# A change to a kernel

A Trainium2 kernel in Tile. Each change is traced through the code before it is run; then its result is given, and at the end why.

## The inputs

From the reference program:

~~~python
D_MODEL = 1024
BATCH = 1
SEQ = 2048
DEPTH = 1
MEM_LEN = 256
HEAD_DIM = 64
CHUNK = 128
A_GROUPS = 4
A_WIDTH = D_MODEL // 2
A_GROUP_W = A_WIDTH // A_GROUPS
SWA_HEADS = 4
SWA_KV_HEADS = 2
SWA_WIDTH = SWA_HEADS * HEAD_DIM
SWA_KV_WIDTH = SWA_KV_HEADS * HEAD_DIM
WINDOW = 128
MEM_HEADS = 4
MEM_WIDTH = MEM_HEADS * HEAD_DIM
MIX_WIDTH = A_WIDTH + SWA_WIDTH + MEM_WIDTH
IN_WIDTH = 2 * A_WIDTH + SWA_WIDTH + 2 * SWA_KV_WIDTH + MEM_WIDTH + MIX_WIDTH
N_BUCKETS = 32
MAX_DISTANCE = 128
EPS = 1e-6
NEG = -1e30
kernel_name = "hymba_gmlp_swa_sink_memxattn_layer"
_drawn_inputs = setup_inputs
def setup_inputs(seed: int = 0) -> dict:
    key = jax.random.key(seed)
    ks = jax.random.split(key, 16)
    f32 = jnp.float32
    x = jax.random.normal(ks[0], (BATCH, SEQ, D_MODEL), f32)
    mem = jax.random.normal(ks[1], (BATCH, MEM_LEN, D_MODEL), f32)
    pre_norm_g = 1.0 + 0.05 * jax.random.normal(ks[2], (DEPTH, D_MODEL), f32)
    post_norm_g = 1.0 + 0.05 * jax.random.normal(ks[3], (DEPTH, D_MODEL), f32)
    mem_norm_g = 1.0 + 0.05 * jax.random.normal(ks[4], (DEPTH, D_MODEL), f32)
    w_in = jax.random.normal(ks[5], (DEPTH, D_MODEL, IN_WIDTH), f32) * D_MODEL ** -0.5
    w_mem_kv = jax.random.normal(ks[6], (DEPTH, D_MODEL, 2 * MEM_WIDTH), f32) * D_MODEL ** -0.5
    v_norm_g = 1.0 + 0.05 * jax.random.normal(ks[7], (DEPTH, A_WIDTH), f32)
    v_norm_b = 0.02 * jax.random.normal(ks[8], (DEPTH, A_WIDTH), f32)
    w_spatial = jax.random.normal(ks[9], (DEPTH, A_GROUPS, CHUNK, CHUNK), f32) * CHUNK ** -0.5
    b_spatial = 1.0 + 0.1 * jax.random.normal(ks[10], (DEPTH, A_GROUPS, CHUNK), f32)
    attn_sinks = 0.5 * jax.random.normal(ks[11], (DEPTH, SWA_HEADS), f32)
    rel_bias = 0.5 * jax.random.normal(ks[12], (N_BUCKETS, SWA_HEADS), f32)
    w_out = jax.random.normal(ks[13], (DEPTH, MIX_WIDTH, D_MODEL), f32) * MIX_WIDTH ** -0.5
    return {"x": x, "mem": mem, "pre_norm_g": pre_norm_g, "post_norm_g": post_norm_g,
            "mem_norm_g": mem_norm_g, "w_in": w_in, "w_mem_kv": w_mem_kv,
            "v_norm_g": v_norm_g, "v_norm_b": v_norm_b, "w_spatial": w_spatial,
            "b_spatial": b_spatial, "attn_sinks": attn_sinks, "rel_bias": rel_bias,
            "w_out": w_out}
def setup_inputs(seed=0):
    import zlib
    import numpy as np
    out = dict(_drawn_inputs(seed))
    spreads = {}
    factors = {'mem_norm_g': 8.0,
     'v_norm_g': 16.544,
     'v_norm_b': 42.891,
     'attn_sinks': 64.0,
     'b_spatial': 5.411,
     'rel_bias': 8.0}
    for name, (base, spread) in spreads.items():
        noise = np.random.default_rng([zlib.crc32(name.encode()), seed]).standard_normal(out[name].shape)
        drawn = base * np.exp(spread * noise) if base else spread * noise
        out[name] = __import__('jax').numpy.asarray(drawn.astype(out[name].dtype))
    for name, factor in factors.items():
        out[name] = (out[name] * factor).astype(out[name].dtype)
    return out
~~~

## The kernel

This version passes the check below. Parts that the changes do not touch are left out, as marked.

~~~python
import math
from contextlib import ExitStack
import concourse.bass as bass
import concourse.tile as tile
from concourse import mybir
from concourse.masks import make_identity
from concourse._compat import with_exitstack
F32 = mybir.dt.float32
F32R = mybir.dt.float32r
AF = mybir.ActivationFunctionType
ALU = mybir.AluOpType
AX = mybir.AxisListType
P = 128
D = 1024
KC = D // P
SEQ = 2048
TS = 512
# ... lines 18 to 25 left out
W_OPS = ("B11", "B21", "B22", "T1", "T2", "T3", "T4")
# ... lines 27 to 56 left out
LAST_SEQ = (("T1", 0), ("B21", 0), ("T1", 1), ("B22", 0), ("B21", 1), ("T1", 2),
            ("B22", 1), ("B21", 2), ("T1", 3), ("B22", 2), ("B21", 3), ("B22", 3))
FIRST_OPS = ("B11", "T2", "T3", "T4")
# ... lines 60 to 68 left out
W_ORDER = ("B11", "T1", "B22", "T3", "T2")
LATE_OPS = ("B21", "T4")
# ... lines 71 to 112 left out
):
    nc = tc.nc
    PSUM = bass.MemoryType.PSUM
    hp = ctx.enter_context(tc.tile_pool(name="hp", bufs=1))
# ... lines 117 to 121 left out
    ps_mm = ctx.enter_context(tc.tile_pool(name="ps_mm", bufs=4, space=PSUM))
# ... lines 123 to 128 left out
    def split(hi, lo, src, lo_engine=None, urgent=False):
        a = nc.scalar.copy(hi, src)
        b = (lo_engine or nc.vector).tensor_tensor(lo, src, f32(hi), ALU.subtract)
# ... lines 132 to 147 left out
    order += [("T2", 0), ("T2", 1)]
    ready = {}
    hs = [hp.tile([P, 2, 4, TS], F32R, name=f"hs{i}") for i in range(4)]
# ... lines 151 to 157 left out
    def at_slot(i, s, k):
        return hs[i][:, s, k] if i < 4 else spare[k // 2][:, s, k % 2 * TS : k % 2 * TS + TS]
    def h(t, s, k):
        return at_slot(H_AT[t][k // 4], s, k % 4)
    def quarter(i, n):
        return hs[i][:, :, 2 * n : 2 * n + 2, :].rearrange("p s k n -> p s (k n)")
# ... lines 164 to 170 left out
    hsum_d = [{n: dram.tile([4, P, TS], F32, name=f"hd_{n}_{p}") for n in ("S1", "S3", "S4")} for p in range(2)]
# ... lines 172 to 180 left out
    def piece_of(op, g, n=1):
        src, c = {"B11": (wst[U_U : U_U + 4], 0), "B21": (wst[U_U : U_U + 4], 1), "B22": (wst[U_Z : U_Z + 4], 1),
                  "T1": (tu_d, 0), "T4": (tu_d, 1), "T3": (tz_d, 0), "T2": (tz_d, 1)}[op]
# ... lines 184 to 245 left out
    def rms_rstd(ss, n, eps, name, tag=""):
        c = ss.shape[-1]
        a = tiny.tile([P, c], F32, tag=f"rs_a{c}", name=f"rsa_{name}")
        nc.vector.tensor_scalar(a, ss, 1.0 / n, eps, ALU.mult, ALU.add)
# ... lines 250 to 252 left out
    def scale_and_shift(st, t):
        twice, apart, spread, rv = (tiny.tile([P, 16], F32, tag=f"v{n}", name=f"v{n}_{t}", bufs=2) for n in ("sum", "dif", "var", "rstd"))
        nc.vector.tensor_tensor(apart, st[:, :, 1], st[:, :, 4], ALU.subtract)
        nc.vector.scalar_tensor_tensor(spread, st[:, :, 2], P * EPS, st[:, :, 5], ALU.add, ALU.add)
        nc.vector.scalar_tensor_tensor(apart, apart, 0.25, apart, ALU.mult, ALU.mult)
        nc.vector.scalar_tensor_tensor(spread, spread, 1.0 / P, apart, ALU.mult, ALU.add)
        nc.gpsimd.tensor_tensor(rv, spread, mhalf, ALU.pow)
        nc.vector.tensor_tensor(twice, st[:, :, 1], st[:, :, 4], ALU.add)
# ... lines 261 to 291 left out
    def next_stats(t):
# ... lines 293 to 303 left out
        def rstd():
            ss = tiny.tile([P, 4], F32, tag="ss", name=f"ss_{t}")
            nc.vector.tensor_tensor(ss, parts[:, 0], parts[:, 1], ALU.add)
# ... lines 307 to 327 left out
    def first_h(xk, k):
        g = g_pre[:, k : k + 1]
        hi = h(0, 0, k)
        if k == 0:
            nc.scalar.mul(hi[:, 0:256], xk[:, 0:256], g)
            nc.vector.tensor_scalar(hi[:, 256:TS], xk[:, 256:TS], g, None, ALU.mult)
        else:
            nc.scalar.mul(hi, xk, g)
        nc.vector.scalar_tensor_tensor(h(0, 1, k), xk, g, f32(hi), ALU.mult, ALU.subtract)
    raw_x = {}
    def load_x(t, ks, tag):
# ... lines 339 to 346 left out
        step = ks[1] - ks[0]
        nc.sync.dma_start(a, xT[t, ks[0] : ks[-1] + 1 : step].rearrange("k p n -> p k n"))
# ... lines 349 to 359 left out
    def group(w, t, tag, pool=None, scaled=True, end=None):
        ps = (pool or ps_mm).tile([P, TS], F32, tag="t" if pool else "mm", name=f"g_{tag}")
        n = 0
        for k in range(KC):
            for wi, hi in ((0, 0), (0, 1), (1, 0)):
                nc.tensor.matmul(ps, w[:, wi, k * P : (k + 1) * P], h(t, hi, k),
# ... lines 366 to 371 left out
        if t == 0 and scaled:
# ... lines 373 to 396 left out
    def bias_constants():
        ad = ps_t.tile([P, 4, P], F32, tag="t", name="ad")
        nc.tensor.matmul(ad, ones, wsp, start=True, stop=True)
        for g in range(4):
            nc.vector.scalar_tensor_tensor(addend[:, g, :], ad[:, g, :], colt[:, 20 + g : 21 + g],
                                           bsp_t[:, g * P : (g + 1) * P], ALU.mult, ALU.add)
# ... lines 403 to 413 left out
    def bias_turned():
        for i in range(2):
            hs = slice(2 * i, 2 * i + 2)
            bt = ps_t.tile([P, 2, 256], F32, tag="t", name=f"bt_{i}")
            nc.tensor.matmul(bt, turn, late["rows"][:, hs, :], start=True, stop=True)
            nc.scalar.copy(bias_0[:, hs, :], bt[:, :, P:])
            nc.vector.tensor_tensor(bias[:, hs, :], bt[:, :, :P], bias_0[:, hs, :], ALU.max)
    MK = cp.tile([P, 4, 2, MEM], F32R, name="MK")
    MV = cp.tile([P, 2, 4, 2, 64], F32R, name="MV")
    def prep_memory():
# ... lines 424 to 434 left out
        mT = lambda s, k: hs[3][:, s, k // 2, k % 2 * MEM : k % 2 * MEM + MEM]
# ... lines 436 to 448 left out
    def project_memory(u):
# ... lines 450 to 452 left out
        for k in range(KC):
            for wi, hi in ((0, 0), (0, 1), (1, 0)):
                nc.tensor.matmul(ps, w[:, wi, k * P : (k + 1) * P], late["mT"](hi, k),
# ... lines 456 to 473 left out
    def turn_values(u):
# ... lines 475 to 477 left out
        hs = slice(2 * (u - 2), 2 * (u - 2) + 2)
        for i in range(2):
            r, hi = late["rstd_mem"][:, i : i + 1], MV[:, i, hs, 0, :]
            nc.scalar.mul(hi, tp[:, i], r)
            nc.vector.scalar_tensor_tensor(MV[:, i, hs, 1, :], tp[:, i], r, f32(hi), ALU.mult, ALU.subtract)
# ... lines 483 to 502 left out
    def window_unit(t, c, S, O, done):
        tag = f"b{t}_{c}"
        first = t == 0 and c == 0
# ... lines 506 to 510 left out
        for kv in range(2):
            hs = slice(2 * kv, 2 * kv + 2)
# ... lines 513 to 517 left out
            if first:
                nc.vector.scalar_tensor_tensor(Lc[:, hs, :P], lg[:, :, P:], scale, bias_0[:, hs, :], ALU.mult, ALU.add)
                continue
            nc.vector.copy_predicated(lg[:, :, P:], earlier[:, None, :].broadcast_to([P, 2, P]), lg[:, :, :P])
            nc.vector.scalar_tensor_tensor(Lc[:, hs, :P], lg[:, :, P:], scale, bias[:, hs, :], ALU.mult, ALU.add)
        nc.vector.tensor_reduce(nm, Lc[:, :, : P + 1], axis=AX.X, op=ALU.max, negate=True)
# ... lines 524 to 534 left out
        if not first:
# ... lines 536 to 542 left out
        terms = [(w, s) for s in range(2) for w in ((1,) if first else (0, 1))]
# ... lines 544 to 550 left out
        for e in range(2):
            nc.vector.tensor_tensor(O[64 * e : 64 * e + 64, :, c * P : (c + 1) * P],
                                    o[0:64, :, e * P : (e + 1) * P], oh[:, :, e * P : (e + 1) * P], ALU.add)
        done()
    pTs = {}
    def memory_unit(t, h, cc, S, O, done):
# ... lines 557 to 566 left out
        nc.vector.tensor_reduce(nm, lg, axis=AX.X, op=ALU.max, negate=True)
# ... lines 568 to 593 left out
        given["vector"] = nc.vector.tensor_tensor(O()[r0 : r0 + 64, h // 2, :], o[0:64, :], oh, ALU.add)
# ... lines 595 to 598 left out
    def silu2(ps, tag, out_tag, bufs):
        G = sp.tile([P, TS], F32, tag=out_tag, name=f"Z_{tag}", bufs=bufs)
        given["scalar"] = nc.scalar.activation(G, ps, AF.Tanh, scale=0.5)
        given["vector"] = nc.vector.scalar_tensor_tensor(G, G, 1.0, ps, ALU.add, ALU.mult)
        return G
    tick, stores_due = [0], []
    def store_later(dst, src, slots=STORE_AFTER):
# ... lines 606 to 614 left out
    def weight_operands(j):
# ... lines 616 to 630 left out
        def difference(new, a, b, at):
            r[new] = r[at]
            for c in (slice(0, 512), slice(512, D)):
                nc.vector.tensor_tensor(r[new][:, c], r[a][:, c], r[b][:, c], ALU.subtract)
        work = [[lambda: operand("B11", "11"), lambda: difference("T1", "12", "11", "11")],
                [lambda: operand("T1", "T1")],
                [lambda: operand("B22", "22"), lambda: difference("T3", "22", "12", "12")],
                [lambda: operand("T3", "T3"), lambda: difference("T2", "22", "T1", "22")],
                [lambda: operand("T2", "T2")],
                [lambda: difference("T4", "21", "T2", "21"), lambda: whole("T4")]]
# ... lines 641 to 689 left out
    def mix(t, g, vg, a):
# ... lines 691 to 693 left out
        nc.vector.scalar_tensor_tensor(a.rearrange("p (a b) -> p a b", a=4), pg, g_v[:, g : g + 1],
                                       addend[:, g, None, :].broadcast_to([P, 4, P]), ALU.mult, ALU.add)
    def set_a(p):
        t0, t1 = 2 * p, 2 * p + 1
        (a, b), (c, d) = H_AT[t0], H_AT[t1]
        places = {"B11": a, "T2": SPARE, "T3": c, "T4": d, "T1": a, "B21": b, "B22": SPARE}
# ... lines 700 to 717 left out
        def product(n, banks, first, then):
# ... lines 719 to 723 left out
            for k in range(4):
                for wi, hi in ((0, 0), (0, 1), (1, 0)):
                    nc.tensor.matmul(banks[g], w[:, wi, k * P : k * P + P], at_slot(places[op], hi, k),
                                     start=first and i == 0, stop=i == 11, skip_group_check=not first)
# ... lines 728 to 730 left out
            then(g, banks[g])
            slot()
        held = {}
# ... lines 734 to 756 left out
        def added(x, bank):
            nc.vector.tensor_tensor(x, bank, x, ALU.add)
# ... lines 759 to 768 left out
        X = [ps_mm.tile([P, TS], F32, tag="mm", name=f"X{g}_{p}") for g in range(4)]
        firsts = (keep_c1, keep_u2, keep_u3, keep_u)
        for n in range(16):
            product(n, X, n < 4, firsts[n // 4])
        Y, Z = {}, {}
        lasts = {"T1": end_z1, "B21": end_u0, "B22": end_z0}
        for n in range(16, 28):
            op, g = SEQ_A[n]
            if op == "T1":
                Y[g] = ps_mm.tile([P, TS], F32, tag="mm", name=f"Y{g}_{p}")
            if op == "B21":
                Z[g] = ps_t.tile([P, TS], F32, tag="t", name=f"Z{g}_{p}")
            product(n, Z if op == "B21" else Y, op != "B22", lasts[op])
    def h_sums(p):
# ... lines 783 to 789 left out
        def whole(name, slot, k, tag, bufs):
            r[name, k] = sp.tile([P, TS], F32, tag=tag, name=f"h{name}_{p}_{k}", bufs=bufs)
            nc.vector.tensor_tensor(r[name, k], f32(at_slot(slot, 0, k)), f32(at_slot(slot, 1, k)), ALU.add)
        def scaled(name, slot, k):
# ... lines 794 to 806 left out
        for k in range(4):
# ... lines 808 to 813 left out
            if p == 0:
                yield steps.pop(0), lambda k=k: scaled("11", a, k)
                yield steps.pop(0), lambda k=k: scaled("12", b, k)
            yield steps.pop(0), lambda k=k: combine("22", "22", "21", k, ALU.add, "S1")
            yield steps.pop(0), lambda k=k: combine("21", "11", "21", k, ALU.subtract, "S3")
            yield steps.pop(0), lambda k=k: combine("11", "22", "11", k, ALU.subtract, None)
            yield steps.pop(0), lambda k=k: combine("12", "12", "11", k, ALU.subtract, "S4")
# ... lines 821 to 824 left out
        yield from ((H_SPARE[p][n], lambda n=n: new_spare(n)) for n in range(2))
        for n, (name, slot, tags) in enumerate((("S3", c, (bcs, e, bcs, e)), ("S1", a, (G, e, G, e)),
                                                ("S4", SPARE, (xk, xk, bcs, xk)))):
# ... lines 828 to 840 left out
    jobs, stages, at = {}, {}, [0]
    def load_operand(op, i):
        for j in range(2):
# ... lines 844 to 847 left out
            nc.sync.dma_start(f32(hs[i][:, :, 2 * j : 2 * j + 2, :]), there.rearrange("p s (k n) -> p s k n", k=2))
    def add_jobs(t, pairs):
        for s, job in pairs:
            assert BASE[t] + s >= at[0], (t, s)
            jobs.setdefault(BASE[t] + s, []).append(job)
    def slot():
        tick[0] += 1
        flush_stores()
        for job in jobs.pop(at[0], []):
            job()
        for stage, f in sorted(stages.pop(at[0], []), key=lambda x: x[0]):
            f()
        at[0] += 1
    def attention(t, SB, SC, O, ZB):
# ... lines 862 to 876 left out
        def stage(first, n):
            if first:
# ... lines 879 to 892 left out
    for t in range(NT):
# ... lines 894 to 898 left out
        if t == 1:
            add_jobs(t, h_sums(0))
            add_jobs(t, [(COPY_SLOT, lambda: nc.sync.dma_start(worw_d["B21"], wst[U_O + 2 : U_O + 4]))])
# ... lines 902 to 905 left out
        if t == 3:
# ... lines 907 to 909 left out
            add_jobs(t, [(Y_WEIGHTS[0], lambda: load_operand("B11", H_AT[3][1])), (Y_WEIGHTS[1], lambda: load_operand("T3", H_AT[2][1]))])
# ... lines 911 to 922 left out
        for j in range(4):
# ... lines 924 to 929 left out
            passes = [(hi, wi, kk) for hi, wi in ((0, 0), (1, 0), (0, 1)) for kk in range(2)]
# ... lines 931 to 934 left out
            for n, (i, hi, wi, kk) in enumerate(steps):
                nc.tensor.matmul(vps[i], h(t, hi, 2 * j + kk)[:, i * P : (i + 1) * P],
                                 w[:, wi, kk * 512 : (kk + 1) * 512],
                                 start=(j == 0 and (hi, wi, kk) == passes[0]),
                                 stop=(j == 3 and (hi, wi, kk) == passes[-1]))
# ... lines 940 to 976 left out
        if t == 0:
            late["mT"] = next(prep)
        ps = group(weight_unit(U_K, t), t, f"k{t}", ps_t)
        for kv in range(2):
            src = ps[64 * kv : 64 * kv + 64, :]
            split(KK[0:64, kv, 0, P:], KK[0:64, kv, 1, P:], src)
            nc.scalar.copy(KK[64:128, kv, :, P:], f32(KK[0:64, kv, :, P:]))
        if t < NT - 1:
            nc.gpsimd.tensor_copy(carry, f32(KK[:, :, :, TS:]))
        slot()
        if t == 0:
            late["mT"] = next(prep)
        def values():
            tp = ps_t.tile([P, 4, 2, 64], F32, tag="t", name=f"svt_{t}")
            for c in range(4):
                nc.tensor.transpose(tp[:, c].rearrange("p a b -> p (a b)"), svs[:, c * P : (c + 1) * P], ident)
            split(SV[:, 1:5, :, 0, :], SV[:, 1:5, :, 1, :], tp)
        add_jobs(t, [(VALUES[t], values)])
        q0 = group(weight_unit(U_Q, t), t, f"q{t}_0", scaled=False)
        SB, SC, O, ZB = [split_heads(q0, f"q{t}_0", "S0")], [], {}, {}
        slot()
        if t == 0:
            bias_constants()
            bias_turned()
        attention(t, SB, SC, O, ZB)
        def slotted(u, tag, scaled=True):
            return group(weight_unit(u, t), t, tag, scaled=scaled)
        if t == 0:
            memory_along()
            project_memory(0)
        SB.append(split_heads(slotted(U_Q + 1, f"q{t}_1", False), f"q{t}_1", "S1"))
        slot()
        for i in range(2):
            if t == 0:
                project_memory(1 + i)
            SC.append(split_heads(slotted(U_MQ + i, f"mq{t}_{i}", False), f"mq{t}_{i}", f"S{2 + i}"))
            slot()
        if t == 0:
            project_memory(3)
        def gate_bc(i):
            ps = slotted(U_Z + 4 + i, f"z{t}_{4 + i}")
            ZB[i] = silu2(ps, f"z{t}_{4 + i}", *(("a", 3) if i > 1 else ("ZB", 2)))
            slot()
        for i in range(4):
            gate_bc(i)
        if t % 2:
            set_a(t // 2)
        assert at[0] == BASE[t] + N_SLOTS[t], (t, at)
    assert not stages and not jobs and not aside, (stages, jobs)
    tick[0] += STORE_AFTER
    T2 = [weight_unit("T2", j) for j in range(2)]
    unused = [w for w in ring if all(w is not x for x in T2)][0]
    flush_stores(True)
    phase.close()
    p2 = ctx.enter_context(tc.tile_pool(name="p2", bufs=1))
    tiny2 = ctx.enter_context(tc.tile_pool(name="tiny2", bufs=2))
    gpost_bc = p2.tile([P, D], F32, name="gpost_bc")
    mhalf2 = tiny2.tile([P, 4], F32, tag="mhalf2", name="mhalf2", bufs=1)
    nc.vector.memset(mhalf2, -0.5)
    def rows(w):
        return lambda s, k: w[:, s, k, :]
    def pieces(ws):
        return lambda s, k: ws[k // 2][:, s, (k % 2) * 512 : (k % 2) * 512 + 512]
    def slot_rows(i):
        return lambda s, k: at_slot(i, s, k)
    ctx.enter_context(tc.manual_schedule(engines={getattr(mybir.EngineType, e) for e in ("PE", "SP", "DVE", "Activation", "Pool")}))
    lo, hi = slice(0, 512), slice(512, D)
    yraw, yops, held = {}, {}, {}
    PLACES = ({"11": 0, "12": 1, "21": 2, "22": 3, "S3": 4}, {"11": 1, "12": 0, "21": 2, "22": 3, "S1": 4})
    def load_y(n, p):
        yraw[n, p] = p2.tile([P, 4, TS], F32, tag=f"y{PLACES[p][n]}", name=f"y{n}_{p}")
        src = yd[2 * p + int(n[0]) - 1, 4 * (int(n[1]) - 1) : 4 * int(n[1])]
        nc.sync.dma_start(yraw[n, p], src.rearrange("k p n -> p k n"))
    def combine(new, a, op, b, p, half, into=None):
        ks = slice(2 * half, 2 * half + 2)
        if (new, p) not in yraw:
            yraw[new, p] = yraw[into, p] if into else p2.tile([P, 4, TS], F32, tag=f"y{PLACES[p][new]}", name=f"y{new}_{p}")
        nc.vector.tensor_tensor(yraw[new, p][:, ks], yraw[a, p][:, ks], yraw[b, p][:, ks], op)
    y_halves = [p2.tile([P, 2, 2, TS], F32R, name=f"yop_{i}") for i in range(3)]
    y_halves.append(unused.rearrange("p s (k n) -> p s k n", k=2))
# ... lines 1057 to 1064 stand in the diff
        nc.scalar.copy(yops[name, p][half][:, 0], yraw[name, p][:, 2 * half : 2 * half + 2])
    def rest(name, p, half):
        w = yops[name, p][half]
        nc.vector.tensor_tensor(w[:, 1], yraw[name, p][:, 2 * half : 2 * half + 2], f32(w[:, 0]), ALU.subtract)
    def squares(o, c, ss, col):
        junk = p2.tile([P, 512], F32, tag="junk", name="junk")
        nc.scalar.activation(junk, o[:, c], AF.Square, accum_out=ss[:, col : col + 1])
    def times_g(o, c):
        nc.vector.tensor_tensor(o[:, c], o[:, c], gpost_bc[:, c], ALU.mult)
    n_xr = [0]
    def residual_load(t, m):
        if n_xr[0] % 4 == 3:
            xr = p2.tile([P, D], F32, tag="xr", name=f"xr_{t}_{m}")
        else:
            xr = raw_tile(f"xr_{t}_{m}")
        n_xr[0] += 1
        nc.sync.dma_start(xr, x[t * TS + m * P : t * TS + (m + 1) * P, :])
        held["xr", t, m] = xr
    def residual_pair(t, m, place):
        xr = p2.tile([P, 2, D], F32, tag=f"y{place}", name=f"xr_{t}_{m}")
        rows2 = x[t * TS + m * P : t * TS + (m + 2) * P]
        nc.sync.dma_start(xr, rows2.rearrange("(i p) d -> p i d", i=2))
        held["xr", t, m], held["xr", t, m + 1] = xr[:, 0], xr[:, 1]
    def first_half(ss_of, p, m, col):
        s = ss_of[p][m][:, col : col + 1]
        nc.vector.tensor_scalar(s, s, 1.0 / D, EPS, ALU.mult, ALU.add)
    def row_scale(ss, col, t, m):
        a = tiny2.tile([P, 1], F32, tag="a1", name=f"a1_{t}_{m}", bufs=4)
        nc.vector.scalar_tensor_tensor(a, ss[:, col : col + 1], 1.0 / D, ss[:, 1 - col : 2 - col], ALU.mult, ALU.add)
        r = tiny2.tile([P, 1], F32, tag="r1", name=f"r1_{t}_{m}", bufs=4)
        nc.gpsimd.tensor_tensor(r, a, mhalf2[:, 0:1], ALU.pow)
        held["r", t, m] = r
    def rows_end(o, t, m, c=slice(0, D)):
        xr = held["xr", t, m]
        held["out", t, m] = into = xr if t < 2 else o
        nc.vector.scalar_tensor_tensor(into[:, c], o[:, c], held["r", t, m], xr[:, c], ALU.mult, ALU.add)
    def rows_out(t, m, c=slice(0, D), queue=None):
        (queue or nc.sync).dma_start(out[t * TS + m * P : t * TS + (m + 1) * P, c], held["out", t, m][:, c])
    work = {}
    def at(step, f, *args):
        work.setdefault(step, []).append((f, args))
    A, B = {}, {"T2": pieces(T2), "B11": slot_rows(1), "T3": slot_rows(3)}
    def place_half(i, s, j):
        return spare[j][:, s] if i == SPARE else quarter(i, j)[:, s]
    def weights(op, i):
        B[op] = slot_rows(i)
        if op not in LATE_OPS:
            load_operand(op, i)
            return
        for j in range(2):
            nc.sync.dma_start(f32(place_half(i, 1, j)), worw_d[op][j])
    def weights_rounded(i, j):
        nc.scalar.copy(place_half(i, 0, j), f32(place_half(i, 1, j)))
    def weights_rest(i, j):
        lower = place_half(i, 1, j)
        nc.vector.tensor_tensor(lower, f32(lower), f32(place_half(i, 0, j)), ALU.subtract)
    def late_weights(op, i, s, *steps):
        at(s, weights, op, i)
        for j, step in enumerate(steps):
            at(step, weights_rounded, i, j)
            at(step, weights_rest, i, j)
    def y_split(name, p, *steps):
        for n, s in enumerate(steps):
            at(s, rounded, name, p, n)
            at(s, rest, name, p, n)
    def y_sum(new, a, op, b, p, into, *steps):
        for n, s in enumerate(steps):
            at(s, combine, new, a, op, b, p, n, into)
    at(0, load_y, "12", 0)
    late_weights("B21", SPARE, 0, 3, 4)
    at(0, load_y, "11", 0)
    at(0, load_y, "21", 0)
    at(1, load_y, "22", 0)
    at(1, lambda: nc.sync.dma_start(gpost_bc, gpost.broadcast_to([P, D])))
    at(4, weights, "T1", 0)
    late_weights("T4", 2, 8, 17, 18)
    at(10, weights, "B22", 1)
    y_split("12", 0, 5, 6)
    y_sum("S3", "11", ALU.subtract, "21", 0, None, 6, 7)
    y_split("S3", 0, 9, 10)
    y_sum("S1", "21", ALU.add, "22", 0, "21", 9, 10)
    y_split("S1", 0, 12, 13)
    y_sum("S2", "22", ALU.subtract, "S3", 0, "S3", 11, 12)
    y_sum("S4", "12", ALU.subtract, "S2", 0, "12", 14, 15)
    y_split("22", 0, 16, 17)
    y_split("S4", 0, 20, 21)
    at(9, load_y, "12", 1)
    at(14, load_y, "21", 1)
    at(18, load_y, "22", 1)
# ... lines 1154 to 1162 stand in the diff
    y_split("S2", 1, 36, 37)
# ... lines 1164 to 1170 stand in the diff
        at(s + 1, lambda: rows_out(t, m))
# ... lines 1172 to 1190 stand in the diff
                f(*args)
            else:
                work.setdefault(step, []).append((f, args))
    def product(a, w, banks, first):
        for m in range(4):
            n = 0
            for k in range(4):
                for s, v in ((0, 0), (0, 1), (1, 0)):
                    nc.tensor.matmul(banks[m], a(s, k)[:, m * P : (m + 1) * P], w(v, k),
                                     start=first and n == 0, stop=n == 11, skip_group_check=not first)
                    n += 1
            yield m
# ... lines 1203 to 1215 stand in the diff
        ob = osb[p] = [p2.tile([P, D], F32, tag=f"ob{m}", name=f"ob{m}_{p}") for m in range(4)]
# ... lines 1217 to 1233 stand in the diff
                    o, cs = keep[p, name]
                    nc.scalar.copy(o[m][:, cs], c)
                do_work(step, True)
# ... lines 1237 to 1243 stand in the diff
                        nc.vector.tensor_tensor(o[:, cs], c, o[:, cs], ALU.add)
# ... lines 1245 to 1272 stand in the diff
    n_buckets, max_distance, window = 32, 128, 128
    dist = 255 - np.arange(383)
    n = np.maximum(dist, 0)
    exact = n_buckets // 2
    large = exact + (np.log(np.maximum(n, 1) / exact) / np.log(max_distance / exact)
                     * (n_buckets - exact)).astype(np.int32)
    bucket = np.where(n < exact, n, np.minimum(large, n_buckets - 1))
    valid = (dist >= 0) & (dist < window)
    hot = np.zeros((n_buckets + 1, 383), np.float32)
    hot[bucket[valid], np.nonzero(valid)[0]] = 1.0
    hot[n_buckets, ~valid] = NEG
    return hot
def kernel(**inputs):
    import numpy as np
    import concourse.bacc as bacc
    from concourse.bass_utils import run_bass_kernel_spmd
    a = {k: np.asarray(v) for k, v in inputs.items()}
    x = a["x"][0]
    mem = a["mem"][0]
    w_in, w_mem, w_out = a["w_in"][0], a["w_mem_kv"][0], a["w_out"][0]
    def by_rows(w):
        return w.reshape(KC, P, w.shape[1]).transpose(1, 0, 2)
    def channels(w, c0):
        return by_rows(w[:, c0 : c0 + P]).reshape(P, D)
    def row_pairs(w, c0, j):
        return by_rows(w[:, c0 : c0 + 512])[:, 2 * j : 2 * j + 2].reshape(P, D)
    units = [row_pairs(w_in, 512, j) for j in range(4)]
    units += [channels(w_in, c) for c in (1408, 1280, 1024, 1152, 1536, 1664)]
    units += [channels(w_in, 1792 + P * i) for i in range(8)]
    units += [channels(w_in, P * i) for i in range(4)]
    units += [row_pairs(w_out, 512 * hf, j) for hf in range(2) for j in range(4)]
    units += [channels(w_mem, P * i) for i in range(4)]
    def column(v):
        return v.reshape(-1, P).T
    arrays = {
        "x": x,
        "xT": x.reshape(NT, TS, KC, P).transpose(0, 2, 3, 1),
        "mem": mem,
        "memT": by_rows(mem.T),
        "wst": np.stack(units),
        "cols": np.concatenate([column(a["pre_norm_g"][0]), column(a["mem_norm_g"][0]),
                                column(a["v_norm_g"][0]), column(a["v_norm_b"][0])], axis=1),
        "gpost": a["post_norm_g"],
        "wspT": a["w_spatial"][0].transpose(2, 0, 1),
        "bsp": a["b_spatial"].reshape(1, 512),
        "sinks": a["attn_sinks"],
        "rel": np.concatenate([a["rel_bias"], np.ones((1, 4), a["rel_bias"].dtype)]),
        "hot": _bucket_pattern(),
    }
    arrays = {f"in_{k}": np.ascontiguousarray(arrays[k]) for k in _ORDER}
    nc = bacc.Bacc("TRN2", target_bir_lowering=False, num_devices=1, dynamic_dma_scratch_size=SCRATCH)
    args = [nc.dram_tensor(n, v.shape, mybir.dt.from_np(v.dtype), kind="ExternalInput").ap()
            for n, v in arrays.items()]
    args.append(nc.dram_tensor("out", (SEQ, D), F32, kind="ExternalOutput").ap())
    with tile.TileContext(nc, schedule_with_timeline_sim=True) as tc:
        kernel_body(tc, *args)
    r = run_bass_kernel_spmd(nc, [arrays], core_ids=[0])
    return r.results[0]["out"].reshape(1, SEQ, D)
~~~

## The check

Each version is built for the chip and then run in the instruction-level simulator with its race detector on. The run must end, and the outputs must be finite and agree with the reference within bounds. A version can fail by a data race, a semaphore race, a deadlock, NaN or inf, wrong values, a read of memory that it has not written, or a refusal by the build. The simulator fills memory that was never written with NaN and refuses most reads of bytes that still belong to an earlier tile. Tile gives a tile its slot at its first write; tiles of one tag take their slots in the order in which the code first writes them, while other ready work may be reordered; a deadlock over slots is found when the kernel is built.

## Change 1, to the kernel above

~~~diff
--- before.py
+++ after.py
@@ -1057,8 +1057,8 @@
     n_yops = [0]
     def rounded(name, p, half):
         if half == 0:
-            if p == 1 and name in ("12", "S4"):
-                yops[name, p] = [hs[2 if name == "12" else 0][:, :, 2 * n : 2 * n + 2, :] for n in range(2)]
+            if p == 1 and name == "S4":
+                yops[name, p] = [hs[0][:, :, 2 * n : 2 * n + 2, :] for n in range(2)]
             else:
                 yops[name, p] = y_halves[2 * (n_yops[0] % 2) :][:2]
                 n_yops[0] += 1
@@ -1154,9 +1154,9 @@
     at(22, load_y, "11", 1)
     at(28, weights, "B11", 1)
     at(40, weights, "B22", 1)
-    y_split("22", 1, 24, 25)
-    y_sum("S1", "21", ALU.add, "22", 1, None, 24, 25)
-    y_split("S1", 1, 28, 29)
+    y_sum("S1", "21", ALU.add, "22", 1, None, 22, 23)
+    y_split("S1", 1, 24, 25)
+    y_split("12", 1, 28, 29)
     y_sum("S3", "11", ALU.subtract, "21", 1, "21", 30, 31)
     y_split("11", 1, 32, 33)
     y_sum("S2", "S1", ALU.subtract, "11", 1, "S1", 32, 33)
@@ -1164,7 +1164,7 @@
     y_sum("S4", "12", ALU.subtract, "S2", 1, "S2", 38, 39)
     y_split("S3", 1, 40, 41)
     y_split("S4", 1, 42, 43)
-    y_split("12", 1, 34, 35)
+    y_split("22", 1, 44, 45)
     osa, osb, ssa, ssb = ([[None] * 4, [None] * 4] for _ in range(4))
     def end_of(rows_of, ss_of, p, t, m, s):
         at(s, lambda: rows_end(rows_of[p][m], t, m))
@@ -1172,19 +1172,20 @@
     for m in range(4):
         at(19 + m, first_half, ssb, 0, m, 1)
         at(19 + m, first_half, ssa, 0, m, 0)
-        at(50 + m, first_half, ssa, 1, m, 1)
+        at(41 + m, first_half, ssa, 1, m, 0)
+        at(48 + m, first_half, ssb, 1, m, 1)
     for m in range(4):
         at(19 + m, residual_load, 1, m)
         end_of(osb, ssb, 0, 1, m, 26 + m)
         at(30 + m, residual_load, 0, m)
         end_of(osa, ssa, 0, 0, m, (34, 35, 36, 37)[m])
-        end_of(osb, ssb, 1, 3, m, 49 + m)
+        end_of(osa, ssa, 1, 2, m, 49 + m)
         if m < 2:
-            end_of(osa, ssa, 1, 2, m, 53 + m)
-    for s, t, m, i in ((37, 3, 0, 3), (39, 3, 2, 1), (43, 2, 0, 2), (47, 2, 2, 4)):
+            end_of(osb, ssb, 1, 3, m, 53 + m)
+    for s, t, m, i in ((37, 2, 0, 1), (40, 2, 2, 0), (43, 3, 0, 2), (47, 3, 2, 4)):
         at(s, residual_pair, t, m, i)
-    at(55, lambda: rows_end(osa[1][2], 2, 2, hi))
-    at(55, rows_out, 2, 2, hi)
+    at(55, lambda: rows_end(osb[1][2], 3, 2, hi))
+    at(55, rows_out, 3, 2, hi)
     def do_work(step, now):
         for f, args in work.pop(step, []):
             if (f in (rounded, weights_rounded)) == now:
@@ -1203,13 +1204,13 @@
     def y_rows(name, p):
         if p == 0 and name in ("11", "S2"):
             return slot_rows(0 if name == "11" else 2)
-        if p == 1 and name in ("12", "S4"):
-            return slot_rows(2 if name == "12" else 0)
+        if p == 1 and name == "S4":
+            return slot_rows(0)
         w = yops[name, p]
         return lambda s, k: w[k // 2][:, s, k % 2]
     steps_of = ((("11", "B11"), ("S2", "T2"), ("12", "B21"), ("S3", "T3"), ("S1", "T1"), ("22", "T4"), ("S4", "B22")),
-                (("22", "T4"), ("S1", "T1"), ("11", "B11"), ("S2", "T2"), ("S3", "T3"), ("S4", "B22"), ("12", "B21")))
-    step, put_off = 0, []
+                (("S1", "T1"), ("12", "B21"), ("11", "B11"), ("S2", "T2"), ("S3", "T3"), ("S4", "B22"), ("22", "T4")))
+    step = 0
     for p in range(2):
         ta, tb = 2 * p, 2 * p + 1
         oa = osa[p] = [p2.tile([P, D], F32, tag=f"oa{m}", name=f"oa{m}_{p}") for m in range(4)]
@@ -1217,17 +1218,17 @@
         sa = ssa[p] = [tiny2.tile([P, 2], F32, tag=f"ssa{m}", name=f"ssa{m}_{p}") for m in range(4)]
         sb = ssb[p] = [tiny2.tile([P, 2], F32, tag=f"ssb{m}", name=f"ssb{m}_{p}") for m in range(4)]
         keep = {(0, "11"): (oa, lo), (0, "S2"): (oa, hi), (0, "S3"): (ob, hi),
-                (1, "22"): (ob, lo), (1, "S1"): (ob, hi), (1, "11"): (oa, lo), (1, "S2"): (oa, hi)}
+                (1, "S1"): (ob, hi), (1, "12"): (oa, lo), (1, "S2"): (oa, hi)}
         ends = {(0, "12"): ((oa, sa, lo),), (0, "S1"): ((ob, sb, hi),), (0, "22"): ((ob, sb, lo),), (0, "S4"): ((oa, sa, hi),),
-                (1, "S3"): ((ob, sb, hi), (ob, sb, lo)), (1, "S4"): ((oa, sa, hi),), (1, "12"): ((oa, sa, lo),)}
+                (1, "11"): ((oa, sa, lo),), (1, "S3"): ((ob, sb, hi),), (1, "S4"): ((oa, sa, hi),), (1, "22"): ((ob, sb, lo),)}
         X = Y = None
         for name, w in steps_of[p]:
-            first = name in ("11", "12", "S1") or (p, name) == (1, "22")
-            if name in ("12", "S1"):
+            first = name in ("11", "12", "S1")
+            if name == "S1" or (p, name) == (0, "12"):
                 Y = [ps_mm.tile([P, 512], F32, tag="mm", name=f"Y{m}_{p}_{name}") for m in range(4)]
             elif first:
                 X = [ps_t.tile([P, 512], F32, tag="t", name=f"X{m}_{p}_{name}") for m in range(4)]
-            banks = Y if name in ("12", "S1", "S4") else X
+            banks = Y if name in ("S1", "S4") or (p, name) == (0, "12") else X
             for m in product(y_rows(name, p), B[w], banks, first):
                 c = banks[m]
                 if (p, name) in keep:
@@ -1237,7 +1238,7 @@
                 scaled = []
                 for os, ss, cs in ends.get((p, name), ()):
                     o = os[m]
-                    if (p, name) == (0, "22"):
+                    if name == "22":
                         squares(c, slice(0, 512), ss[m], 0)
                         nc.vector.tensor_tensor(o[:, cs], c, gpost_bc[:, cs], ALU.mult)
                     else:
@@ -1245,28 +1246,17 @@
                         squares(o, cs, ss[m], int(cs is hi))
                         scaled.append((o, cs))
                 do_work(step, False)
-                def scales(p=p, name=name, m=m, ta=ta, tb=tb, sa=sa, sb=sb, scaled=scaled):
-                    if (p, name) == (1, "S3"):
-                        first_half(ssb, 1, m, 1)
-                    if (p, name) in ((0, "22"), (1, "S3")):
-                        row_scale(sb[m], 0, tb, m)
-                    elif (p, name) == (0, "S4"):
-                        row_scale(sa[m], 1, ta, m)
-                    elif (p, name) == (1, "12"):
-                        row_scale(sa[m], 0, ta, m)
-                    for o, cs in scaled:
-                        times_g(o, cs)
-                for f in put_off:
-                    f()
-                put_off = [scales]
-                if (p, name) != (1, "S3"):
-                    scales()
-                    put_off = []
+                if name == "22":
+                    row_scale(sb[m], 0, tb, m)
+                elif name == "S4":
+                    row_scale(sa[m], 1, ta, m)
+                for o, cs in scaled:
+                    times_g(o, cs)
                 step += 1
     assert not work
     for m, c, q in ((2, lo, nc.scalar), (3, hi, nc.sync), (3, lo, nc.scalar)):
-        rows_end(osa[1][m], 2, m, c)
-        rows_out(2, m, c, q)
+        rows_end(osb[1][m], 3, m, c)
+        rows_out(3, m, c, q)
 _ORDER = ["x", "xT", "mem", "memT", "wst", "cols", "gpost", "wspT", "bsp", "sinks", "rel", "hot"]
 def _bucket_pattern():
     import numpy as np
~~~

### Trace

1. The diff, hunk by hunk.
 - `rounded`: for p=1, "12" leaves `hs[2]` and takes a pair from `y_halves`. "S4" stays in `hs[0]`.
 - Schedule of sums and splits: S1 sum at 22/23, S1 split at 24/25, "12" split at 28/29, "22" split at 44/45. This touches tags y0 to y4 and the `y_halves` rotation.
 - Ends: `first_half`, `end_of` and `residual_pair` are moved. Row block t=2 now finishes before t=3.
 - `y_rows` and `steps_of`: p=1 order becomes S1, 12, 11, S2, S3, S4, 22. `put_off` is removed.
 - `keep`, `ends`, `first`, X/Y selection: pools `ps_t` and `ps_mm`, tags `oa{m}` and `ob{m}`.
 - Row scaling is now inline, with tags a1 and r1. The tail finishes `osb[1]` for t=3.

2. Step numbers. Each product has four values of m, and p=0 has seven products, so p=0 covers steps 0..27. For p=1: S1 28..31, 12 32..35, 11 36..39, S2 40..43, S3 44..47, S4 48..51, 22 52..55.

3. Do the operand pairs collide? The `y_halves` takers by step in p=0 are 12, S3, S1, 22, S4, so `n_yops` reaches 5. In p=1:
 - S1 at 24 takes pair 1, last read by p=0 "22" at 23.
 - 12 at 28 takes pair 0, last read by p=0 S4 at 27.
 - 11 at 32 takes pair 1, after S1 ends at 31.
 - S2 at 36 takes pair 0, after 12 ends at 35.
 - S3 at 40 takes pair 1, after 39.
 - 22 at 44 takes pair 0, after S2 ends at 43.
 - S4 goes to `hs[0]` at 42, while T1 is last used at 31.
 Each is filled before its product. T4 must now survive in slot 2 until 55, and the removed `hs[2 if name == "12" else 0]` was the only printed p=1 writer there. The operands hold.

4. Is the raw data intact? S1 = 21 + 22 at 22/23 writes y4, last read as p=0 S2 by the S4 sum at 14/15. S3 overwrites 21 at 30/31, after S1 has read it. S2 overwrites S1 at 32/33, after S1's split at 24/25. S4 overwrites S2 at 38/39, after `y_split("S2", 1, 36, 37)`. The residual pairs take y1 at 37 (last read 33), y0 at 40 (last read 39), y2 at 43 (last read 41) and y4 at 47 (last read 43). All follow.

5. Does the algebra survive the new order? S1·T1 starts Y and is kept in ob hi. 12·B21 starts X and is kept in oa lo. 11·B11 starts a new X and adds oa lo. S2 then accumulates in X and is kept in oa hi. S3 accumulates in X and adds ob hi. S4 accumulates in Y (S1·T1 + S4·B22) and adds oa hi. 22 accumulates in X and gives ob lo. These are the same four sums as p=0 forms. The second X starts at 36+m, after the copies at 32+m have read the first. The start flags are right because `first` covers 11, 12 and S1.

6. Are the statistics in order? ssa column 0 is squared at 36+m and halved at 41+m, and row_scale uses it at 48+m. ssb column 1 is squared at 44+m and halved at 48+m, and used at 52+m. r for t=3 at 52+m reuses slots last read by `rows_end` of t=2 at 49+m. The final work is at step 55 and the tail, so `assert not work` is met.

7. Are the output tiles free when p=1 first writes them? `oa = osa[p] = [p2.tile([P, D], F32, tag=f"oa{m}", ...)]` comes from `p2`, opened with `bufs=1`. Thus `oa0_1` needs the slot of `oa0_0`. The last reader of `oa{m}_0` is `rows_end`, which computes `o[:, c] * r + xr[:, c]`, placed by the unchanged `end_of(osa, ssa, 0, 0, m, (34, 35, 36, 37)[m])`.
 Formerly the first p=1 write to oa was the keep of "11" at 36+m, two steps after that read. Now the keep `(1, "12"): (oa, lo)` writes at 32+m, so the write for m=0 is at step 32 and the old tile's read at step 34. The write stands earlier in the program than the read that frees its slot.
 For ob, the first p=1 write is at 28+m and the p=0 reads are at 26+m, so ob is in order.

8. Is this only a stall, or a cycle? All of PE, SP, DVE, Activation and Pool are inside `tc.manual_schedule`, so each engine takes the written order. The Trainium skill's PSUM page also describes the ScalarE and VectorE queues as strict FIFO. At step 32, ScalarE receives:
 - first `nc.scalar.copy(o[m][:, cs], c)` into `oa0_1`, which waits for the release of `oa0_0`;
 - then, through `do_work(step, True)`, `rounded("11", 1, 0)`.
 VectorE receives in `do_work(32, False)` `rest("11", 1, 0)`, whose operand `f32(w[:, 0])` is written by that `rounded`. Only later, at step 34, does it receive `rows_end` for `oa0_0`.
 The waits are therefore: the copy for `oa0_1` on `rows_end` at 34; `rows_end` behind `rest` at 32 on VectorE; `rest` on `rounded` at 32; `rounded` behind the copy on ScalarE. That closes a circle.

9. Could another free slot or a reordering break it? The tag has one buffer, and no `bufs=` is given on the tile call. Even without the step-32 pair, `y_split("11", 1, 32, 33)` puts a second `rounded` and `rest` at step 33, still before step 34. Moving VectorE's `rows_end` ahead would break the manual order. Both the copy and `rest` are unconditional.

10. Weighing. Operands, raw tiles, sums and statistics all close. The one fault is the early first write of `oa0_1`, certain because engine order and the single slot are fixed. Data would not be corrupted, since the slot wait protects `oa0_0`; the instructions can never proceed instead. The forecast is a deadlock over the `oa0` slot, met first while the kernel is built.

Verdict before the run: it deadlocks (chance of passing: 4 in 100).

### Result

The version deadlocked.

~~~text
DeadlockException: Deadlock detected!
Tile oa0_1_6462 (needed by I-6567, InstTensorCopy from kernel.py::1236) is waiting for a slot of tag 'oa0' of pool 'p2' (bufs=1); all of that tag's slots are held by oa0_0_5906.
If the tiles on a line above must be live at the same time, raise bufs= for their tag or give some of them another tag.
  line 1317, in kernel: with tile.TileContext(nc, schedule_with_timeline_sim=True) as tc:
~~~

## Trying a fix

Step 7 found it: oa0_1, first written by the copy I-6567 (line 1236), waits for the bufs=1 slot that oa0_0 holds. Each p=0 rows_end must precede the write at 32+m. Moving it to 31+m supplies that and keeps the new product order.

~~~diff
--- before.py
+++ after.py
@@ -1179,5 +1179,5 @@
         end_of(osb, ssb, 0, 1, m, 26 + m)
         at(30 + m, residual_load, 0, m)
-        end_of(osa, ssa, 0, 0, m, (34, 35, 36, 37)[m])
+        end_of(osa, ssa, 0, 0, m, 31 + m)
         end_of(osa, ssa, 1, 2, m, 49 + m)
         if m < 2:
~~~

Every oa{m}_0 is now read at 31+m, one step before oa{m}_1 is written. Its row scale is issued at 24+m and its residual rows at 30+m, so both precede the read. The new risk is small: stores move to 32+m on SP, which frees residual tiles earlier. No tile is added, so space is unchanged. A second fault hidden by the deadlock, in the PSUM tiles or the moved statistics, remains possible but the printed orders close. Chance of passing: 90 in 100.

The patched version passed the check.

The pass confirms that a read at 31+m frees each `oa{m}` slot before the write at 32+m; it says nothing of the circle through `rounded`, and the patched version was not run on a chip. The patch cures the fault for the check and keeps the new product order. `rows_end` now follows its residual load by one step instead of four. Issuing `residual_load` earlier could widen that distance again, but alone it would not remove the fault.

## Why change 1 failed

The deciding rule is that a tag with one buffer gives its slot to a new tile only after the last use of the old one, here the read in `rows_end`. It comes from `bufs=1` on `p2` and from the build's message. Before the change, the product order protected these lines: the first p=1 write to each `oa{m}` stood two steps after the read.

On a chip. The build stops while the instructions are being ordered, so no program exists and nothing reaches a chip.

The trace in hindsight. The deciding step is 7, which sets the first write at 32 against the last read at 34, and its numbers hold; step 8 adds the engine cycle. The word "halved" in step 6 is wrong: `first_half` multiplies by `1.0 / D` and adds `EPS`, which leaves the order found there unchanged. The message does not show the circle through `rounded` and `rest`, which rests on the reading that `manual_schedule` keeps the written order on each engine. The operand, sum and statistics findings of steps 3 to 6 concern lines that the repair leaves alone, and the pass of the patched version agrees with them.

To carry over. When products are reordered under a manual schedule, recompute the step of the first write to each tile that takes over a slot. Compare it with the step of the last use of the tile that holds the slot, including uses placed by unchanged schedule lines. The build deadlocks when that last use itself waits, directly or through other engines, behind the new write.
